# A change to a kernel

A Trainium2 kernel in Tile. Each change is traced through the code before it is run; then its result is given, and at the end why.

## The inputs

From the reference program:

~~~python
D_MODEL = 1024
BATCH = 1
SEQ = 256
DEPTH = 2
N_EVEN = (DEPTH + 1) // 2
N_ODD = DEPTH // 2
ALPHA = (2.0 * DEPTH) ** 0.25
BETA = (8.0 * DEPTH) ** -0.25
LN_EPS = 1e-5
POOL_WINDOWS = (2, 4, 8, 16)
POOL_GROUPS = len(POOL_WINDOWS)
POOL_CH = D_MODEL // 8
POOL_WIDTH = POOL_GROUPS * POOL_CH
HEAD_DIM = 64
N_Q_HEADS = D_MODEL // 128
N_KV_HEADS = 2
Q_GROUP = N_Q_HEADS // N_KV_HEADS
ATTN_WIDTH = N_Q_HEADS * HEAD_DIM
KV_WIDTH = N_KV_HEADS * HEAD_DIM
WINDOW = 128
BLOCK = 128
EVEN_IN = POOL_WIDTH + ATTN_WIDTH + 2 * KV_WIDTH
EVEN_MIX = POOL_WIDTH + ATTN_WIDTH
CHUNK = 128
SG_WIDTH = D_MODEL
SG_GROUPS = 8
SG_CH = SG_WIDTH // SG_GROUPS
D_FF = ((8 * D_MODEL // 3 + 127) // 128) * 128
N_EXPERTS = 8
TOP_K = 2
D_FF_EXPERT = 7 * D_MODEL // 2
kernel_name = "hybrid_pool_swa_gmlp_moe_deepnorm_adaln"
_first_inputs = setup_inputs
_narrow_inputs = setup_inputs
~~~

The reference program's inputs, by name, type and shape:

~~~text
x: float32 [1, 256, 1024]
c: float32 [1, 1024]
ada_w: float32 [2, 1024, 6144]
ada_b: float32 [2, 6144]
ln_g: float32 [2, 2, 1024]
ln_b: float32 [2, 2, 1024]
ev_w_in: float32 [1, 1024, 1280]
ev_pool_w: float32 [1, 4, 128, 128]
ev_pool_scale: float32 [1, 512]
ev_sink: float32 [1, 8]
ev_w_out: float32 [1, 1024, 1024]
od_w_in: float32 [1, 1024, 2048]
od_sg_ln_g: float32 [1, 1024]
od_sg_ln_b: float32 [1, 1024]
od_w_s: float32 [1, 8, 128, 128]
od_b_s: float32 [1, 8, 128]
od_w_out: float32 [1, 1024, 1024]
ffn_w_gate: float32 [1, 1024, 2816]
ffn_w_up: float32 [1, 1024, 2816]
ffn_w_down: float32 [1, 2816, 1024]
moe_w_router: float32 [1, 1024, 8]
moe_w_gate: float32 [1, 8, 1024, 3584]
moe_w_up: float32 [1, 8, 1024, 3584]
moe_w_down: float32 [1, 8, 3584, 1024]
~~~

## The kernel

This version passes the check below. Parts that the changes do not touch are left out, as marked.

~~~python
import math
import concourse.bass as bass
from concourse import masks, mybir
F32 = mybir.dt.float32
F32R = mybir.dt.float32r
I32 = mybir.dt.int32
AF = mybir.ActivationFunctionType
ALU = mybir.AluOpType
AX = mybir.AxisListType
P = 128
D = 1024
KD = D // P
S = 256
NT = S // P
ALPHA = (2.0 * 2) ** 0.25
EPS = 1e-5
DFF = 2816
NFB = DFF // P
FE = 3584
NFE = FE // 512
NE = 8
# ... lines 22 to 27 stand in the diff
RAW = "raw"
def trunk(*args, **kw):
    from contextlib import ExitStack
    with ExitStack() as es:
        trunk_(es, *args, **kw)
def trunk_(es, tc, stream, experts, blocks, x, xT, c, columns, ada_w, ln_g, ln_b, ev_w_in, pool_w, ev_sink, ev_w_out,
          od_w_in, od_sg_ln_g, od_sg_ln_b, w_sT, od_b_s, od_w_out, ffn_w_gate, ffn_w_up, ffn_w_down, out):
    nc = tc.nc
    V, A, G, T = nc.vector, nc.scalar, nc.gpsimd, nc.tensor
    QB = QW = nc.sync
    PSUM = bass.MemoryType.PSUM
    from contextlib import ExitStack
    ENG = mybir.EngineType
    es.enter_context(tc.manual_schedule(engines={ENG.SP}))
    in_order = es.enter_context(ExitStack())
# ... lines 43 to 49 stand in the diff
    last8 = pool("last8", 1)
    last4 = pool("last4", 1)
    sml = pool("sml", 2)
    w_in0 = ev_w_in[0]
    w_out0 = ev_w_out[0]
    expert_of = {0: 0}
    def cols(w, c0, n, k0=0, nk=KD):
        return w[k0 * P:(k0 + nk) * P, c0:c0 + n].reshape(nk, P, n).transpose(1, 0, 2)
    def rows(w, r0, nr=2):
        return w[r0:r0 + nr * P, :].reshape(nr, P, -1).transpose(1, 0, 2)
    def block(at, k):
        if isinstance(at, tuple):
# ... lines 62 to 66 left out
    def stack(ws):
        import numpy as np
        return np.stack(ws, 1)
    def wtile(dt, name):
        return wp.tile([P, 1024], dt, tag="w", name=name)
    class Stream:
# ... lines 73 to 93 left out
        def add(self, src, what=None, n=2):
            k = src.shape[1] // n
            self.units.append(range(len(self.halves), len(self.halves) + n))
            for i in range(n):
                self.put(src[:, i * k:(i + 1) * k], what)
        def put(self, src, what):
            self.halves.append(what)
            self.src.append((len(blocks), src.shape[1]))
            blocks.append(src)
        def add_expert(self, r, halves, what=None):
            self.units.append(range(len(self.halves), len(self.halves) + len(halves)))
            for i, k in halves:
                self.halves.append(what)
                self.src.append(((r, i), k))
        def load(self, place=None):
            src = block(*self.src[self.loaded])
            if place is None:
                place = wtile(F32, "raw")
                self.live += 1
            else:
                self.guests.add(self.loaded)
            raw = place.rearrange("p (k n) -> p k n", k=src.shape[1])
# ... lines 116 to 129 left out
        def step(self):
# ... lines 131 to 165 left out
        def soon(self, n, fn):
            self.todo.append((self.beats + n, fn))
# ... lines 168 to 173 left out
        def get(self):
            unit = self.units[self.gets]
            self.gets += 1
            self.flush(self.AGE)
            for i in unit:
                while i not in self.parts:
                    self.step()
                part = self.parts.pop(i)
                self.ready -= 1
                self.prefetch()
                if self.halves[i] == RAW:
                    for kk in range(part.shape[1]):
                        yield part[:, kk, :]
                    self.live -= i not in self.guests
                else:
                    hi, lo = part
                    for kk in range(hi.shape[1]):
                        yield hi[:, kk, :], lo[:, kk, :]
                    self.live -= 2
                if self.eager:
                    self.fill()
                self.beat()
    st = Stream()
# ... lines 197 to 199 left out
    def add_ada(l, part, kks):
        if (l, part) not in mod:
            mod[l, part] = cst.tile([P, KD], F32, name=f"mod{l}{part}")
        def work(kk, raw):
            i = l * 48 + part * 8 + kk
            V.tensor_tensor_reduce(raw[:, 0, :], raw[:, 0, :], cond, 1.0, adab[:, i:i + 1], ALU.mult, ALU.add,
                                   accum_out=mod[l, part][:, kk:kk + 1])
            if part in (2, 5) and kk % 4 == 3:
                st.late.append((st.gets, lambda: gate(kk // 4)))
        def gate(n):
            if n == 0:
                gates[l, part] = t4.tile([P, D], F32, tag="gt", name="gt")
            ps = psum_a[0]()
            for k in range(4):
                T.matmul(ps[:, k * P:(k + 1) * P], lhsT=mod[l, part][:, n * 4 + k:n * 4 + k + 1].to_broadcast([P, P]),
                         rhs=ident, start=True, stop=True)
            A.activation(gates[l, part][:, n * 512:(n + 1) * 512], ps, AF.Copy)
        for kk in kks:
# ... lines 218 to 222 left out
    for kk in range(KD):
        add_ada(0, 0, (kk,))
        add_ada(0, 1, (kk,))
        st.add(stack([w[kk] for w in w_qp]), RAW, 1)
        if kk % 4 == 0:
            st.add(cols(w_in0, 1024, 256, kk, 4), RAW, 1)
    n_in = len(st.halves)
    add_ada(0, 2, range(KD))
    for kk in range(KD):
        st.add(rows(w_out0, kk * P, 1), RAW, 1)
# ... lines 233 to 237 left out
    for g in range(NFB // 2 + 1):
        if g < NFB // 2:
            for i, w in enumerate((ffn_w_gate, ffn_w_up)):
                st.add(cols(w[0], g * 256, 256), None if g else RAW)
                for _ in range(ADA[g]):
                    add_ada(*rest.pop(0))
        if g:
            st.add(rows(ffn_w_down[0], g * 256 - 256))
    st.phase_end()
    for nh in range(2):
        for k0 in (0, 4):
            st.add(cols(od_w_in[0], D + nh * 512, 512, k0, 4), None if nh else RAW)
    for j in range(4):
        st.add(cols(od_w_in[0], j * 256, 256))
    for j in range(4):
        st.add(rows(od_w_out[0], j * 256))
        add_ada(*rest.pop(0))
    assert not rest
    st.phase_end()
# ... lines 257 to 269 stand in the diff
                st.add_expert(r, unit, RAW)
        else:
            unit = [half for k in ks for half in k]
# ... lines 273 to 279 stand in the diff
        if i > 0:
            expert_units(2, steps[i - 1])
    expert_units(2, steps[-1])
    st.phase_end()
    def mm3(ps, l, r, start, stop):
        T.matmul(ps, lhsT=l[0], rhs=r[0], start=start, stop=False)
        T.matmul(ps, lhsT=l[0], rhs=r[1], start=False, stop=False)
        T.matmul(ps, lhsT=l[1], rhs=r[0], start=False, stop=stop)
    oh0 = cst.tile([P, NT, P], F32, name="oh0")
    upto = oh0[:, 1, :]
    ident = cst.tile([P, P], F32, name="ident")
    masks.make_identity(nc, ident)
    ones = cst.tile([P, P], F32, name="ones")
    V.memset(ones, 1.0)
    mhalf = cst.tile([P, 1], F32, name="mhalf")
    V.memset(mhalf, -0.5)
    def bcast_row(row_ap, tag):
        bt = t4.tile([P, D], F32, tag=tag, name=tag, bufs=1)
        QB.dma_start(bt, row_ap.to_broadcast([P, D]))
        return bt
    psum_a = [None]
    def fold(ml, part, l, j, name):
        st.ensure(ada_end[ml, part + 1])
        sh, sc = mod[ml, part], mod[ml, part + 1]
        sa = cst.tile([P, KD], F32, name=name + "sa")
        sb = cst.tile([P, KD], F32, name=name + "sb")
        V.tensor_tensor(sa, lncol(0, l, j), sc, op=ALU.mult)
        V.tensor_tensor(sb, lncol(1, l, j), sc, op=ALU.mult)
        V.tensor_tensor(sb, sb, sh, op=ALU.add)
# ... lines 309 to 316 left out
    def rstd_of(mv):
        ve = sml.tile([P, 1], F32, tag="ve", name="ve")
        V.tensor_scalar(ve, mv[:, 1:2], EPS, None, op0=ALU.add)
        rs = sml.tile([P, 1], F32, tag="rs", name="rs")
        G.tensor_tensor(rs, ve, mhalf, op=ALU.pow)
        return mv[:, 0:1], rs
    def at_once(stages):
        for _ in stages:
            pass
    def affine_rows(l, j):
        return bcast_row(ln_g[l, j:j + 1, :], "lng"), bcast_row(ln_b[l, j:j + 1, :], "lnb")
    def next_x(z, rows):
        gr, br = rows
        for t in range(NT):
            xt[t] = t4.tile([P, D], F32, tag="x", name="x")
            V.tensor_tensor(xt[t], z[t], gr, op=ALU.mult)
            yield 3
            V.tensor_tensor(xt[t], xt[t], br, op=ALU.add)
            yield 3
    def select(pos, e, base, oh, small=False):
        for t in range(NT):
            dst, src = oh[:, t, :], slot
            if small:
                dst = dst.rearrange("p (b n) -> p b n", b=2)
                src = slot[:, 0:PLACES].unsqueeze(1).to_broadcast([P, 2, PLACES])
            V.tensor_scalar(dst, src, float(base), pos[:, t, e:e + 1], op0=ALU.add, op1=ALU.is_equal)
        return oh
    xt = [t4.tile([P, D], F32, tag="x", name=f"x{t}") for t in range(NT)]
    with ExitStack() as ph:
        ppool = lambda name, bufs, **kw: ph.enter_context(tc.tile_pool(name=name, bufs=bufs, **kw))
        t8 = ppool("t8", 1)
        slots = [(t8, "c"), (last8, "d"), (t8, "a"), (t8, "b")]
# ... lines 349 to 365 left out
        psy = ppool("psy", 4, space=PSUM)
        psa = ppool("psa", 4, space=PSUM)
# ... lines 368 to 373 left out
        attn = t4.tile([P, 4, S], F32, tag="gt", name="attn")
# ... lines 375 to 396 left out
        V.tensor_scalar(one_plus, one_plus, 1.0, None, op0=ALU.add)
# ... lines 398 to 411 left out
        st.AHEAD, st.AGE = 0, 99
# ... lines 413 to 417 left out
        held = last4.tile([P, 8, P], F32, tag="r", name="held")
# ... lines 419 to 427 left out
        def in_rows(kk):
            first, last = kk == 0, kk == KD - 1
# ... lines 430 to 452 left out
        for kk in range(KD):
# ... lines 454 to 458 left out
        st.ROOM = 12
# ... lines 460 to 520 left out
            o = hp.tile([P, 8, 64], F32, tag="hf", name="o")
# ... lines 522 to 529 left out
        def out_proj(src):
            y = [[psy.tile([P, 512], F32, tag="y", name="y") for _ in range(2)] for _ in range(NT)]
            yield y
            def add(ks, ts=range(NT)):
# ... lines 534 to 542 left out
            ws = list(zip(range(4, 8), list(st.get()) + list(st.get())))
# ... lines 544 to 567 left out
        ws = []
# ... lines 569 to 580 left out
        for kk in range(1, 4):
# ... lines 582 to 586 left out
        for kk in range(4, KD):
# ... lines 588 to 593 left out
        def norm_modulate(y, gt, mods, hf, use, split=True):
            z = [t4.tile([P, D], F32, tag="z", name="z", bufs=2) for _ in range(NT)]
            sa, sb = mods
            def stats(t):
                s6 = sml.tile([P, 2, 6], F32, tag="s6", name="s6")
                for h in range(2):
                    sl = slice(h * 512, h * 512 + 512)
# ... lines 601 to 622 left out
            for h in range(2):
                sl = slice(h * 512, h * 512 + 512)
# ... lines 625 to 630 left out
            for h in range(2):
                sl = slice(h * 512, h * 512 + 512)
# ... lines 633 to 639 left out
            hh, hl = (big([P, KD, S], F32R, name=n) for n in ("hh", "hl"))
# ... lines 641 to 646 left out
        hf = t8.tile([P, KD, S], F32, tag="a", name="hf")
        ws = [list(st.get()) for _ in range(2)]
        def gu_tile(t):
            ps = psa.tile([P, 2, S], F32, tag="a", name="psgu")
            for k in range(KD):
                for i in range(2):
                    T.matmul(ps[:, i, :], lhsT=hf[:, k, t * P:(t + 1) * P], rhs=ws[i][k], start=k == 0 and i == 0,
                             stop=k == KD - 1 and i == 1)
            gus.append(ps)
        def gu_act(t, ps):
            A.activation(gu0[:, t, :], ps[:, 0, :], AF.Silu)
            V.tensor_tensor(gu0[:, t, :], gu0[:, t, :], ps[:, 1, :], op=ALU.mult)
        gus = []
        z, h = norm_modulate(y, gates[0, 2], folded, hf, gu_tile)
# ... lines 661 to 664 left out
        y = [[psy.tile([P, 512], F32, tag="y", name="y") for _ in range(2)] for _ in range(NT)]
        acts = [big([P, 2, 2, S], F32R, name="acts") for _ in range(2)]
        NG = NFB // 2
        def ffn_gu(g):
            pss = [psa.tile([P, 2, S], F32, tag="a", name="psgu") for _ in range(2)]
            sg = hp.tile([P, 2, S], F32, tag="hf", name="sg")
            for i in range(2):
                for k, w in enumerate(st.get()):
# ... lines 673 to 678 left out
                if i == 0:
                    A.activation(sg, pss[0], AF.Silu)
            V.tensor_tensor(sg, sg, pss[1], op=ALU.mult)
            hi_lo(acts[g % 2][:, 0], acts[g % 2][:, 1], sg)
        def gu_turned():
            ps = psa.tile([P, 2, S], F32, tag="a", name="psT")
            for t in range(NT):
                for b in range(2):
                    T.transpose(ps[:, b, t * P:(t + 1) * P], gu0[:, t, b * P:(b + 1) * P], ident)
            hi_lo(acts[0][:, 0], acts[0][:, 1], ps)
        def ffn_down(g):
            act = [(acts[g % 2][:, 0, b, :], acts[g % 2][:, 1, b, :]) for b in range(2)]
            for b, w in enumerate(st.get()):
# ... lines 692 to 695 left out
        def ffn_down_last():
            units = [(acts[g % 2][:, :, b], w) for g in (NG - 2, NG - 1) for b, w in enumerate(list(st.get()))]
            for t in range(NT):
                for i, (act, w) in enumerate(units):
# ... lines 700 to 702 left out
        for g in range(1, NG):
            ffn_gu(g)
            if g == 1:
                at_once(next_x(z, affine_rows(0, 0)))
                earlier = cst.tile([P, NE, NE], F32, name="earlier")
                G.iota(earlier, pattern=[[1, NE], [-1, NE]], base=0, channel_multiplier=0, allow_small_or_imprecise_dtypes=True)
                G.tensor_scalar(earlier, earlier, 0.0, None, op0=ALU.is_gt)
                G.iota(upto, pattern=[[1, P]], base=0, channel_multiplier=-1, allow_small_or_imprecise_dtypes=True)
                G.tensor_scalar(upto, upto, 0.0, None, op0=ALU.is_ge)
                slot = cst.tile([P, P], F32, name="slot")
                G.iota(slot, pattern=[[1, P]], base=0, channel_multiplier=0, allow_small_or_imprecise_dtypes=True)
# ... lines 714 to 719 stand in the diff
            else:
                ffn_down(g - 1)
        ffn_down_last()
        st.AHEAD = 0
        sa, sb = fold(1, 0, 0, 1, "m1")
        ps2 = []
        hf = t8.tile([P, KD, S], F32, tag="b", name="hf")
        ws = list(st.get()) + list(st.get())
        def v_half(t):
            ps2.append(psa.tile([P, 512], F32, tag="a", name="psv"))
            for k, w in enumerate(ws):
                T.matmul(ps2[t], lhsT=hf[:, k, t * P:(t + 1) * P], rhs=w, start=k == 0, stop=k == KD - 1)
        z, h = norm_modulate(y, gates[0, 5], (sa, sb), hf, v_half)
        st.AHEAD = 8
        st.ROOM = 10
        st.prefetch()
        at_once(next_x(z, affine_rows(0, 1)))
        st.AGE = 99
        sg = big([P, 2, D], F32, name="sg")
        sgg, sgb = sg[:, 0, :], sg[:, 1, :]
        QB.dma_start(sgg, od_sg_ln_g[0:1, :].to_broadcast([P, D]))
        QB.dma_start(sgb, od_sg_ln_b[0:1, :].to_broadcast([P, D]))
        wsT = last4.tile([P, 8, P], F32, tag="r", name="wsT")
        QW.dma_start(wsT, w_sT)
        vn = [t4.tile([P, D], F32, tag="z", name="vn") for _ in range(NT)]
        s6s = [sml.tile([P, 2, 6], F32, tag="s6", name="s6") for _ in range(NT)]
        for n in range(2):
            if n:
                ps2 = [psa.tile([P, 512], F32, tag="a", name="psv") for _ in range(NT)]
                for u in range(2):
                    for k, w in enumerate(st.get()):
# ... lines 751 to 753 left out
            for t in range(NT):
                A.activation(vn[t][:, n * 512:(n + 1) * 512], ps2[t], AF.Gelu_apprx_tanh)
                V.bn_stats(s6s[t][:, n, :], vn[t][:, n * 512:(n + 1) * 512])
        for t in range(NT):
# ... lines 758 to 760 left out
            V.tensor_scalar(vn[t], vn[t], mu, rs, op0=ALU.subtract, op1=ALU.mult)
            V.tensor_tensor(vn[t], vn[t], sgg, op=ALU.mult)
            V.tensor_tensor(vn[t], vn[t], sgb, op=ALU.add)
        uT = big([P, KD, S], F32, name="uT")
        for u in range(4):
            if u == 3:
                st.AHEAD = 4
            ps = psa.tile([P, 2, S], F32, tag="a", name="psu")
            for k, w in enumerate(st.get()):
# ... lines 770 to 772 left out
            A.activation(uT[:, u * 2:u * 2 + 2, :], ps, AF.Gelu_apprx_tanh)
        ph_ = big([P, KD, S], F32R, name="ph_")
        pl_ = big([P, KD, S], F32R, name="pl_")
        for g in range(0, 8, 2):
            ps = psa.tile([P, 2, NT, P], F32, tag="a", name="pssv")
            for i in range(2):
                T.matmul(ps[:, i], lhsT=ident[0:8, g + i:g + i + 1].to_broadcast([8, P]),
                         rhs=bs.unsqueeze(1).to_broadcast([8, NT, P]), start=i == 0, stop=False)
# ... lines 781 to 784 left out
            pf = hp.tile([P, 2, S], F32, tag="hf", name="pf")
            V.tensor_tensor(pf, uT[:, g:g + 2, :], ps.rearrange("p g t n -> p g (t n)"), op=ALU.mult)
            hi_lo(ph_[:, g:g + 2, :], pl_[:, g:g + 2, :], pf)
        st.AHEAD = 8
        rows10 = affine_rows(1, 0)
        proj = out_proj((ph_, pl_))
        st.ROOM = 10
        y = next(proj)
        for _ in range(4):
            next(proj)
        st.ends.pop(0)
        st.AHEAD = 3
        at_once(proj)
        last = [None]
        def last8_half(n):
            if n == 0:
                last[0] = last8.tile([P, 2, D], F32, tag="d", name="guests")
            return last[0][:, n, :]
        st.extra = [lambda: last4.tile([P, D], F32, tag="r", name="guest"), lambda: last8_half(0), lambda: last8_half(1),
                    lambda: t4.tile([P, D], F32, tag="x", name="guest"), lambda: t4.tile([P, D], F32, tag="x", name="guest")]
        st.guest(2)
        st.ROOM = 4
# ... lines 807 to 810 left out
        st.AHEAD = 0
        ws = []
# ... lines 813 to 816 left out
        def dense(u, t):
            for kk in range(u * 4, u * 4 + 4):
                T.matmul(pg0[t], lhsT=hT[:, kk, t * P:(t + 1) * P], rhs=ws[kk], start=kk == 0, stop=kk == KD - 1)
        def tile_there(t):
            if t == 0:
                ws.extend(st.get())
# ... lines 823 to 827 left out
        z, _ = norm_modulate(y, gates[1, 2], (sa, sb), hT, tile_there, split=False)
        st.guest(2)
        lg = cst.tile([P, NT, NE], F32, name="lg")
        V.tensor_copy(lg, pslg[:, 0:NT * NE].rearrange("p (t e) -> p t e", t=NT))
        mask = cst.tile([P, NT, NE], F32, name="mask")
        table = cst.tile([P, 6, NE], F32, name="table")
        posm, gate, counts = table[:, 0:2, :], table[:, 2:4, :], table[:, 4, :]
        V.tensor_copy(table[:, 5, :], slot[:, 0:NE])
        rank = cst.tile([P, NT, NE], F32, name="rank")
        for t in range(NT):
            oth = lg[:, t:t + 1, :].to_broadcast([P, NE, NE])
            own = lg[:, t, :].unsqueeze(2).to_broadcast([P, NE, NE])
            gtr = sml.tile([P, NE, NE], F32, tag="gtr", name="gtr", bufs=1)
            eq = sml.tile([P, NE, NE], F32, tag="eq", name="eq", bufs=1)
            V.tensor_tensor(gtr, oth, own, op=ALU.is_gt)
            V.tensor_tensor(eq, oth, own, op=ALU.is_equal)
            V.tensor_tensor(eq, eq, earlier, op=ALU.mult)
            V.tensor_tensor(gtr, gtr, eq, op=ALU.add)
            V.tensor_reduce(rank[:, t, :], gtr, op=ALU.add, axis=AX.X)
        V.tensor_scalar(mask, rank, 2.0, None, op0=ALU.is_lt)
        mx = sml.tile([P, NT], F32, tag="mx", name="mx")
        V.tensor_reduce(mx, lg, op=ALU.max, axis=AX.X)
        V.tensor_tensor(gate, lg, mx.unsqueeze(2).to_broadcast([P, NT, NE]), op=ALU.subtract)
        st.AHEAD = 4
        st.prefetch()
        A.activation(gate, gate, AF.Exp)
        ps = psa.tile([P, 512], F32, tag="a", name="pspos")
# ... lines 855 to 859 left out
        V.tensor_tensor(posm, mask, ps[:, 0:NT * NE].rearrange("p (t e) -> p t e", t=NT), op=ALU.mult)
        V.tensor_scalar(posm, posm, -1.0, None, op0=ALU.add)
        V.tensor_copy(counts, ps[:, 2 * NE:3 * NE])
        V.tensor_tensor(gate, gate, mask, op=ALU.mult)
        sm = sml.tile([P, NT], F32, tag="sme", name="sme")
        V.tensor_reduce(sm, gate, op=ALU.add, axis=AX.X)
        V.reciprocal(sm, sm)
        V.tensor_tensor(gate, gate, sm.unsqueeze(2).to_broadcast([P, NT, NE]), op=ALU.mult)
        select(posm, 0, 0, oh0)
        ws.extend(st.get())
# ... lines 870 to 872 left out
        g0 = t4.tile([P, NT, 512], F32, tag="gt", name="g0")
        for t in range(NT):
            A.activation(g0[:, t, :], pg0[t], AF.Copy)
    with ExitStack() as ph:
        ppool = lambda name, bufs, **kw: ph.enter_context(tc.tile_pool(name=name, bufs=bufs, **kw))
        mA = ppool("mA", 1)
        mB = ppool("mB", 1)
        ma = ppool("ma", 2)
# ... lines 881 to 887 stand in the diff
            ps = pst.tile([P, 4, P], F32, tag="t", name="psg")
            for k in range(4):
                kk = q * 4 + k
                for t in range(NT):
                    T.matmul(ps[:, k, 0:n], lhsT=z[t][:, kk * P:(kk + 1) * P], rhs=oh[:, t, 0:n],
                             start=t == 0, stop=t == NT - 1)
            return ps[:, :, 0:n]
        def affine(dst, ps, q):
            for k in range(4):
                kk = q * 4 + k
                A.activation(dst[:, k, :], ps[:, k, :], AF.Identity, scale=sa[:, kk:kk + 1], bias=sb[:, kk:kk + 1])
        def expert_in(s, res):
            r = RANKS[s]
# ... lines 901 to 918 stand in the diff
                hf = m2.tile([P, 4, P], F32, tag="hf", name="hf")
                affine(hf, ps, q)
                yield 1
                A.activation(hh[:, sl, :], hf, AF.Copy)
                yield 1
                V.tensor_tensor(hl[:, sl, :], hf, hh[:, sl, :], op=ALU.subtract)
                yield 10
            if s == NE - 1:
                ungated, oh = oh, m1.tile([P, NT, P], F32, tag="oh", name="og", bufs=2)
# ... lines 928 to 938 stand in the diff
                st.soon(n, lambda: by_halves(stages))
        halves_of = [slice(b * PLACES, (b + 1) * PLACES) for b in range(2)]
        def up_gate(step, h, ps):
            s, fs = step
            if RANKS[s] not in SMALL:
                for u in range(2):
                    for k, w in enumerate(st.get()):
                        kk = u * 4 + k
                        mm3(ps, sl2(h, lambda a: a[:, kk, :]), w, kk == 0, kk == KD - 1)
                return
            ws = st.get()
            for kk in range(0, KD, 2):
                if len(fs) == 2:
                    w = [next(ws) for _ in range(4)]
                    pairs = [(w[k], w[2 + k]) for k in range(2)]
                else:
                    w = [next(ws) for _ in range(2)]
                    pairs = [(w[k][:, 0:S], w[k][:, S:2 * S]) for k in range(2)]
                for k, pair in enumerate(pairs):
                    for rows_, w in zip(halves_of, pair):
# ... lines 959 to 964 stand in the diff
            small = RANKS[s] in SMALL
            n = 2 if small and len(fs) == 1 else 4
            for k in range(n):
                T.transpose(ps[:, k, :], act[:, k * P:(k + 1) * P], ident)
            ah = ma.tile([P, 4, P], F32 if small else F32R, tag="ah", name="ah")
            al = None if small else ma.tile([P, 4, P], F32R, tag="al", name="al")
            res[:] = ah, al
            yield 1
            A.activation(ah[:, 0:n, :], ps[:, 0:n, :], AF.Copy)
            if not small:
# ... lines 975 to 981 stand in the diff
            elif small:
                ws = st.get()
                for kk in range(4):
                    pair = [next(ws) for _ in range(2)]
                    for n in range(2):
# ... lines 987 to 992 stand in the diff
                for u in range(2):
                    for k, w in enumerate(st.get()):
                        kk = u * 2 + k
                        for n in range(2):
                            mm3(y[n], sl2(aT, lambda a: a[:, kk, :]), sl2(w, lambda a: a[:, n * 512:(n + 1) * 512]),
# ... lines 998 to 1007 stand in the diff
        def expert_out(y, res):
# ... lines 1009 to 1014 stand in the diff
                V.tensor_tensor(yf[:, sl], y[n], gt[:, sl], op=ALU.mult)
                yield 1
# ... lines 1017 to 1033 stand in the diff
                    yield 1
        def load_raw(r, i, k):
            raw_units[0] += 1
            if raw_units[0] % 2:
                w2 = last8.tile([P, 2, D], F32, name="w2", tag="d")
                ws = [w2[:, i, :] for i in range(2)]
            else:
                ws = [mp.tile([P, D], F32, name="w2", tag="hl") for mp in (mA, mB)]
            raw = []
            for half, w in enumerate(ws):
                src = block((r, i + half), k)
                w = w.rearrange("p (k n) -> p k n", k=k)
                nc.sync.dma_start(w, src)
                raw += [w[:, j, :] for j in range(k)]
            return raw
        raw_units = [0]
        def overflow(r, base):
            oh = select(pos_by, r, base, m1.tile([P, NT, P], F32, tag="oh", name="oh", bufs=2))
# ... lines 1052 to 1058 stand in the diff
                    ps = psa.tile([P, 512], F32, tag="a", name="ps2")
                    for k0 in (0, 4):
                        r_ = load_raw(r, f * 12 + w * 4 + k0 // 2, 2)
# ... lines 1062 to 1068 stand in the diff
                for k in range(4):
                    T.transpose(ps[:, k, :], act[:, k * P:(k + 1) * P], ident)
                aT = m2.tile([P, 4, P], F32, tag="hf", name="aT2")
                A.copy(aT, ps)
                if f == NFE - 1:
                    for n in range(2):
                        r_ = load_raw(r, f * 12 + 8 + n * 2, 2)
                        for kk in range(4):
                            T.matmul(y[n], lhsT=aT[:, kk, :], rhs=r_[kk], start=False, stop=kk == 3)
                    continue
                for u in range(2):
                    r_ = load_raw(r, f * 12 + 8 + u * 2, 1)
                    for k in range(2):
                        kk = u * 2 + k
                        for n in range(2):
                            T.matmul(y[n], lhsT=aT[:, kk, :], rhs=r_[k][:, n * 512:(n + 1) * 512],
                                     start=f == 0 and kk == 0, stop=False)
            yf = mB.tile([P, D], F32, tag="hh", name="yf2")
            for n in range(2):
                sl = slice(n * 512, n * 512 + 512)
                V.tensor_tensor(yf[:, sl], y[n], gt[:, sl], op=ALU.mult)
            ps = pst.tile([P, 512], F32, tag="t", name="pso2")
            for t in range(NT):
                T.transpose(ps[:, t * P:(t + 1) * P], oh[:, t, :], ident)
            ohT = m1.tile([P, S], F32, tag="oh", name="ohT2", bufs=2)
            A.copy(ohT, ps[:, 0:S])
            at_once(scatter(r, ohT, (yf,)))
# ... lines 1096 to 1101 stand in the diff
        def sort():
            key = sml.tile([P, NE], F32, tag="key", name="key", bufs=1)
            V.tensor_copy(key, counts)
            V.memset(key[:, 0:1], -1.0)
            oth, own = key.unsqueeze(1).to_broadcast([P, NE, NE]), key.unsqueeze(2).to_broadcast([P, NE, NE])
            less = sml.tile([P, NE, NE], F32, tag="gtr", name="less", bufs=1)
            eq = sml.tile([P, NE, NE], F32, tag="eq", name="eq", bufs=1)
            V.tensor_tensor(less, oth, own, op=ALU.is_lt)
            V.tensor_tensor(eq, oth, own, op=ALU.is_equal)
            yield 1
            V.tensor_tensor(eq, eq, earlier, op=ALU.mult)
            V.tensor_tensor(less, less, eq, op=ALU.add)
            order = sml.tile([P, NE], F32, tag="order", name="order", bufs=1)
            V.tensor_reduce(order, less, op=ALU.add, axis=AX.X)
            yield 1
            V.tensor_tensor(eq, order.unsqueeze(1).to_broadcast([P, NE, NE]), slot[:, 0:NE].unsqueeze(2).to_broadcast([P, NE, NE]),
                            op=ALU.is_equal)
            for i in range(6):
                V.tensor_tensor(less, eq, table[:, i, :].unsqueeze(1).to_broadcast([P, NE, NE]), op=ALU.mult)
                V.tensor_reduce(by_rank[:, i, :], less, op=ALU.add, axis=AX.X)
                if i % 2:
                    yield 1
            over = sml.tile([1, NE + 1], F32, tag="over", name="over", bufs=1)
            V.tensor_tensor(over[:, 0:NE], by_rank[0:1, 4, :], places[0:1, :], op=ALU.subtract)
# ... lines 1126 to 1129 left out
        by_halves(sort())
        prev = None
        for i, step in enumerate(steps):
            s, fs = step
            final = i == len(steps) - 1
            if fs[0] == 0 and s > 0:
                cur = nxt
            if step == (0, (2,)):
                for r in range(1, NE):
                    expert_of[r] = nc.values_load(found[:, r:r + 1], engines=[ENG.SP], min_val=0, max_val=NE - 1)
            if (3 in fs) and s + 1 < NE:
                nxt = [None, None]
                by_halves(expert_in(s + 1, nxt))
# ... lines 1143 to 1148 stand in the diff
            if (s, fs[0]) == (3, 0):
# ... lines 1150 to 1172 stand in the diff
                    by_halves(expert_out(y, ys))
                    st.soon(10, lambda a=(RANKS[pstep[0]], pohT, ys): by_halves(scatter(*a)))
            prev = (step, aT, ohT)
        while st.todo:
            st.beat()
# ... lines 1178 to 1189 stand in the diff
            down_half(step, aT, y, n)
            V.tensor_tensor(yf[n], y[n], gt[:, halves[n]], op=ALU.mult)
        mus = [None] * NT
        def summed_up(t, n):
            ps = total[n][t]
            T.matmul(ps, lhsT=ohT[:, t * P:(t + 1) * P], rhs=yf[n], start=False, stop=True)
            V.bn_stats(s6[t][:, n, :], ps)
            if n == 1:
# ... lines 1198 to 1200 left out
                if t == 0:
                    G.tensor_scalar(nb, mu, -1.0, rs, op0=ALU.mult, op1=ALU.mult)
        nb = sml.tile([P, 1], F32, tag="nb", name="nb")
        for n in range(2):
            for t in range(NT):
                T.matmul(total[n][t], lhsT=ident, rhs=yacc[t][:, halves[n]], start=True, stop=False)
# ... lines 1207 to 1211 left out
        for t, (mu, rs) in enumerate(mus):
            for n in (1, 0):
                o = ma.tile([P, 512], F32, tag=("ah", "al")[n], name="o")
                src, dst = total[n][t], out[0, t * P:(t + 1) * P, halves[n]]
                if t == 0 and n == 1:
                    A.activation(o, src, AF.Identity, scale=rs, bias=nb)
                    G.tensor_tensor(o, o, lng[:, halves[n]], op=ALU.mult)
                    G.tensor_tensor(o, o, lnb[:, halves[n]], op=ALU.add)
                    A.dma_start(dst, o)
                else:
                    V.scalar_tensor_tensor(src, src, mu, lng[:, halves[n]], op0=ALU.subtract, op1=ALU.mult)
                    V.scalar_tensor_tensor(o, src, rs, lnb[:, halves[n]], op0=ALU.mult, op1=ALU.add)
# ... lines 1224 to 1227 left out
def kernel(**inputs):
# ... lines 1229 to 1234 left out
    for name in _SMALL:
        a = np.ascontiguousarray(inputs[name])
        arrays[f"in_{name}"] = a
        args[name] = nc.dram_tensor(f"in_{name}", a.shape, mybir.dt.from_np(a.dtype), kind="ExternalInput").ap()
    def laid_out(name, a):
        arrays[f"in_{name}"] = np.ascontiguousarray(a)
        args[name] = nc.dram_tensor(f"in_{name}", a.shape, F32, kind="ExternalInput").ap()
# ... lines 1242 to 1271 left out
~~~

## The check

Each version is built for the chip and then run in the instruction-level simulator with its race detector on. The run must end, and the outputs must be finite and agree with the reference within bounds. A version can fail by a data race, a semaphore race, a deadlock, NaN or inf, wrong values, a read of memory that it has not written, or a refusal by the build. The simulator fills memory that was never written with NaN and refuses most reads of bytes that still belong to an earlier tile. Tile gives a tile its slot at its first write; tiles of one tag take their slots in the order in which the code first writes them, while other ready work may be reordered; a deadlock over slots is found when the kernel is built.

## Change 1, to the kernel above

~~~diff
--- before.py
+++ after.py
@@ -22,6 +22,8 @@
 RANKS = (0, 1, 7, 6, 2, 5, 4, 3)
 SMALL = (1, 2, 3)
 PLACES = 64
+MIDDLE = (4, 5, 6, 7)
+MORE = 32
 EXPERT = 12 * NFE
 WINDOWS = (2, 4, 8, 16)
 BIG = 1e33
@@ -43,7 +45,7 @@
     engines = {ENG.DVE, ENG.PE, ENG.Activation, ENG.Pool}
     in_order.enter_context(tc.manual_schedule(engines=engines))
     pool = lambda name, bufs, **kw: es.enter_context(tc.tile_pool(name=name, bufs=bufs, **kw))
-    NW = 34
+    NW = 30
     wp = pool("wp", NW)
     cst = pool("cst", 1)
     t4 = pool("t4", 2)
@@ -257,13 +259,17 @@
     def expert_units(stage, step):
         s, fs = step
         r = RANKS[s]
+        if r in MIDDLE and stage < 2:
+            if stage == 0:
+                st.add_expert(r, [(f * 12 + w * 4 + u, 2) for u in range(4) for w in range(2) for f in fs], RAW)
+            return
         if stage < 2:
             ks, what = [[(f * 12 + stage * 4 + u, 2) for u in range(4)] for f in fs], None
         elif fs[-1] == NFE - 1:
             ks, what = [[(fs[0] * 12 + 8 + n * 2 + u, 2) for u in range(2)] for n in range(2)], None
         else:
             ks, what = [[(f * 12 + 8 + u, 1) for u in range(4)] for f in fs], None
-        if r in SMALL:
+        if r in SMALL or r in MIDDLE:
             if len(fs) == 2:
                 ks = [[half for pair in zip(*ks) for half in pair]]
             for unit in ks:
@@ -273,7 +279,7 @@
             for u in range(2):
                 st.add_expert(r, unit[u * 2:u * 2 + 2], RAW if (s, fs[0], stage) == (0, 0, 0) else what)
     steps = [(s, fs) for s in range(NE) for fs in
-             (((0, 1), (2, 3), (4, 5), (6,)) if RANKS[s] in SMALL else [(f,) for f in range(NFE)])]
+             (((0, 1), (2, 3), (4, 5), (6,)) if RANKS[s] in SMALL + MIDDLE else [(f,) for f in range(NFE)])]
     for i, step in enumerate(steps):
         for stage in range(2):
             expert_units(stage, step)
@@ -714,6 +720,7 @@
                 places = cst.tile([P, NE], F32, name="places")
                 G.memset(places, float(P))
                 G.memset(places[:, SMALL[0]:SMALL[-1] + 1], float(PLACES))
+                G.memset(places[:, MIDDLE[0]:MIDDLE[-1] + 1], float(PLACES + MORE))
             if g == NG - 1:
                 st.ends.pop(0)
                 st.AHEAD, st.ROOM = 2, 9
@@ -881,7 +888,7 @@
         m2 = ppool("m2", 2)
         m1 = ppool("m1", 1)
         psa = ppool("psa2", 2, space=PSUM)
-        psy = ppool("psy2", 2, space=PSUM)
+        psy = ppool("psy2", 3, space=PSUM)
         pst = ppool("pst2", 2, space=PSUM)
         yacc = xt
         def gather(oh, q, n=P):
@@ -901,18 +908,22 @@
             small = r in SMALL
             oh = select(pos_by, r, 0, m1.tile([P, NT, P], F32, tag="oh", name="oh", bufs=2), small) if s else oh0
             here = (mA, mB)[s % 2]
-            if small:
-                h = here.tile([P, KD, PLACES], F32, tag="hh", name="hs")
+            middle = r in MIDDLE
+            n = PLACES if small else PLACES + MORE if middle else P
+            if small or middle:
+                h = here.tile([P, KD, n], F32, tag="hh", name="hs")
             else:
                 h = hh, hl = tuple(here.tile([P, KD, P], F32R, tag=n, name=n) for n in ("hh", "hl"))
             ohT = m1.tile([P, S], F32 if s == NE - 1 else F32R, tag="ohT", name="ohT", bufs=2)
-            res[:] = h, ohT
+            if middle:
+                ohM = m1.tile([P, 2, S], F32R, tag="ohM", name="ohM", bufs=2)
+            res[:] = h, (ohT, ohM) if middle else ohT
             yield 10
             for q in range(2):
                 sl = slice(q * 4, q * 4 + 4)
-                ps = gather(oh, q, PLACES if small else P)
+                ps = gather(oh, q, n)
                 yield 1
-                if small:
+                if small or middle:
                     affine(h[:, sl, :], ps, q)
                     yield 10
                     continue
@@ -928,11 +939,25 @@
                 for t in range(NT):
                     V.tensor_scalar(oh[:, t, :], ungated[:, t, :], gate_by[:, t, r:r + 1], None, op0=ALU.mult)
                 yield 2
+            if middle:
+                oh = select(pos_by, r, 0, m1.tile([P, NT, P], F32, tag="oh", name="oh", bufs=2), True)
+                more = m1.tile([P, NT, P], F32, tag="oh", name="more", bufs=2)
+                for t in range(NT):
+                    V.tensor_scalar(more[:, t, :].rearrange("p (b n) -> p b n", b=4),
+                                    slot[:, PLACES:PLACES + MORE].unsqueeze(1).to_broadcast([P, 4, MORE]), 0.0,
+                                    pos_by[:, t, r:r + 1], op0=ALU.add, op1=ALU.is_equal)
+                yield 2
             ps = pst.tile([P, 512], F32, tag="t", name="pso")
             for t in range(NT):
                 T.transpose(ps[:, t * P:(t + 1) * P], oh[:, t, :], ident)
+            if middle:
+                for t in range(NT):
+                    T.transpose(ps[:, S + t * P:S + (t + 1) * P], more[:, t, :], ident)
             yield 1
             A.activation(ohT, ps[:, 0:S], AF.Copy)
+            if middle:
+                for n in range(2):
+                    A.activation(ohM[:, n, :], ps[:, S:2 * S], AF.Copy, scale=quarters[:, n:n + 1])
         def by_halves(stages):
             n = next(stages, None)
             if n:
@@ -959,6 +984,44 @@
                         T.matmul(ps[rows_, 0:w.shape[-1]], lhsT=h[:, kk + k, :], rhs=w, start=kk + k == 0, stop=kk + k == KD - 1)
             for _ in ws:
                 pass
+        def both(step, h, pg, pu, pm):
+            s, fs = step
+            ws = st.get()
+            for kk in range(0, KD, 2):
+                w = [next(ws) for _ in range(4 * len(fs))]
+                for k in range(2):
+                    if len(fs) == 2:
+                        g, u = (w[k], w[2 + k]), (w[4 + k], w[6 + k])
+                    else:
+                        g, u = ((a[:, 0:S], a[:, S:2 * S]) for a in (w[k], w[2 + k]))
+                    n = g[0].shape[-1]
+                    flags = dict(start=kk + k == 0, stop=kk + k == KD - 1)
+                    for ps, pair in ((pg, g), (pu, u)):
+                        for rows_, a in zip(halves_of, pair):
+                            T.matmul(ps[rows_, 0:n], lhsT=h[:, kk + k, 0:PLACES], rhs=a, **flags)
+                    for b, a in enumerate(u + g):
+                        T.matmul(pm[b * MORE:(b + 1) * MORE, 0:n], lhsT=h[:, kk + k, PLACES:], rhs=a, **flags)
+            for _ in ws:
+                pass
+        def act_T_both(step, act, actm, res):
+            n = 2 if len(step[1]) == 1 else 4
+            ah = ma.tile([P, 4, P], F32, tag="ah", name="ah")
+            am = ma.tile([P, 4, 2 * MORE], F32, tag="al", name="am")
+            res[:] = ah, am
+            ps = pst.tile([P, 4, P], F32, tag="t", name="psT")
+            for k in range(n):
+                T.transpose(ps[:, k, :], act[:, k * P:(k + 1) * P], ident)
+            yield 1
+            A.activation(ah[:, 0:n, :], ps[:, 0:n, :], AF.Copy)
+            ps = pst.tile([P, 4, 2 * MORE], F32, tag="t", name="psTm")
+            for k in range(n):
+                T.transpose(ps[:, k, :], actm[0:2 * MORE, k * P:(k + 1) * P], ident[0:2 * MORE, 0:2 * MORE])
+            yield 1
+            V.tensor_copy(am[:, 0:n, :], ps[:, 0:n, :])
+        def down_more(am, k, b, w, y, first, last):
+            for n, a in w:
+                q = b * 2 + n
+                T.matmul(y[q * MORE:(q + 1) * MORE, :], lhsT=am[:, k, b * MORE:(b + 1) * MORE], rhs=a, start=first, stop=last)
         def act_T(step, act, res):
             s, fs = step
             ps = pst.tile([P, 4, P], F32, tag="t", name="psT")
@@ -975,7 +1038,7 @@
                 V.tensor_tensor(al, ps, ah, op=ALU.subtract)
         def down(step, aT, y):
             s, fs = step
-            small = RANKS[s] in SMALL
+            small = RANKS[s] in SMALL + MIDDLE
             if fs[-1] == NFE - 1:
                 for n in range(2):
                     down_half(step, aT, y, n)
@@ -987,6 +1050,10 @@
                         for rows_, w in zip(halves_of, pair):
                             T.matmul(y[n][rows_, :], lhsT=aT[0][:, kk, rows_], rhs=w[:, n * 512:(n + 1) * 512],
                                      start=fs[0] == 0 and kk == 0, stop=False)
+                    if RANKS[s] in MIDDLE:
+                        for b, w in enumerate(pair):
+                            down_more(aT[1], kk, b, [(n, w[:, n * 512:(n + 1) * 512]) for n in range(2)], y[2],
+                                      fs[0] == 0 and kk == 0, False)
                 for _ in ws:
                     pass
             else:
@@ -998,10 +1065,13 @@
                                 fs[0] == 0 and kk == 0, False)
         def down_half(step, aT, y, n):
             ws = list(st.get())
-            if RANKS[step[0]] in SMALL:
+            if RANKS[step[0]] in SMALL + MIDDLE:
                 for k in range(2):
                     for b, rows_ in enumerate(halves_of):
                         T.matmul(y[n][rows_, :], lhsT=aT[0][:, k, rows_], rhs=ws[b * 2 + k], start=False, stop=k == 1)
+                    if RANKS[step[0]] in MIDDLE:
+                        for b in range(2):
+                            down_more(aT[1], k, b, [(n, ws[b * 2 + k])], y[2], False, k == 1)
             else:
                 for k, w in enumerate(ws):
                     mm3(y[n], sl2(aT, lambda a: a[:, k, :]), w, False, k == 3)
@@ -1009,6 +1079,9 @@
             yhl = last8.tile([P, 2, D], F32R, tag="d", name="yhl")
             yh, yl = yhl[:, 0, :], yhl[:, 1, :]
             res[:] = yh, yl
+            if len(y) == 3:
+                yq = m1.tile([P, 2, 512], F32R, tag="yq", name="yq")
+                res.append(yq)
             sls = [slice(n * 512, n * 512 + 512) for n in range(2)]
             yf = last4.tile([P, D], F32, tag="r", name="yf")
             for n, sl in enumerate(sls):
@@ -1017,17 +1090,27 @@
             for sl in sls:
                 A.activation(yh[:, sl], yf[:, sl], AF.Copy)
                 yield 1
+            if len(y) == 3:
+                ym = m2.tile([P, 512], F32, tag="hf", name="ym")
+                V.tensor_tensor(ym, y[2], gtm, op=ALU.mult)
+                yield 1
+                A.activation(yq[:, 0, :], ym, AF.Copy)
             for sl in sls:
                 V.tensor_tensor(yl[:, sl], yf[:, sl], yh[:, sl], op=ALU.subtract)
                 yield 1
+            if len(y) == 3:
+                V.tensor_tensor(yq[:, 1, :], ym, yq[:, 0, :], op=ALU.subtract)
         def scatter(r, ohT, ys):
             for t in range(NT):
                 for n in range(2):
                     sl = slice(n * 512, n * 512 + 512)
                     ps = pst.tile([P, 512], F32, tag="t", name="pssc")
-                    for i, yy in enumerate(ys):
-                        T.matmul(ps, lhsT=ohT[:, t * P:(t + 1) * P], rhs=yy[:, sl], start=i == 0,
-                                 stop=i == len(ys) - 1)
+                    oT, oM = ohT if isinstance(ohT, tuple) else (ohT, None)
+                    ops = [(oT, yy[:, sl]) for yy in ys[:2]]
+                    if oM is not None:
+                        ops += [(oM[:, n, :], ys[2][:, i, :]) for i in range(2)]
+                    for i, (l, yy) in enumerate(ops):
+                        T.matmul(ps, lhsT=l[:, t * P:(t + 1) * P], rhs=yy, start=i == 0, stop=i == len(ops) - 1)
                     yield 1
                     V.scalar_tensor_tensor(yacc[t][:, sl], ps, gate_by[:, t, r:r + 1], yacc[t][:, sl],
                                            op0=ALU.mult, op1=ALU.add)
@@ -1052,7 +1135,7 @@
             h2 = mA.tile([P, KD, P], F32, tag="hh", name="h2")
             for q in range(2):
                 affine(h2[:, q * 4:q * 4 + 4, :], gather(oh, q), q)
-            y = [psa.tile([P, 512], F32, tag="b", name="y2") for _ in range(2)]
+            y = [psy.tile([P, 512], F32, tag="y", name="y2") for _ in range(2)]
             for f in range(NFE):
                 gu = []
                 for w in range(2):
@@ -1062,7 +1145,7 @@
                         for k in range(4):
                             T.matmul(ps, lhsT=h2[:, k0 + k, :], rhs=r_[k], start=k0 + k == 0, stop=k0 + k == KD - 1)
                     gu.append(ps)
-                act = m2.tile([P, 512], F32, tag="act", name="act2")
+                act = m2.tile([P, 512], F32, tag="act", name="act2", bufs=3)
                 A.activation(act, gu[0], AF.Silu)
                 V.tensor_tensor(act, act, gu[1], op=ALU.mult)
                 ps = pst.tile([P, 4, P], F32, tag="t", name="psT2")
@@ -1096,6 +1179,11 @@
         gt = gates[1, 5]
         cur = [None, None]
         at_once(expert_in(0, cur))
+        quarters = cst.tile([P, 2], F32, name="quarters")
+        for q in range(4):
+            for n in range(2):
+                G.memset(quarters[q * MORE:(q + 1) * MORE, n:n + 1], float(q % 2 == n))
+        gtm = cst.tile([P, 512], F32, name="gtm")
         by_rank = cst.tile([P, 6, NE], F32, name="by_rank")
         pos_by, gate_by = by_rank[:, 0:2, :], by_rank[:, 2:4, :]
         found = cst.tile([1, NE + 1], I32, name="found")
@@ -1143,6 +1231,10 @@
             if step == (0, (5,)):
                 cnt = nc.values_load(found[:, NE:NE + 1], min_val=0, max_val=S)
                 by_halves(next_x(z, rows10))
+            if step == (0, (4,)):
+                for q in range(4):
+                    A.activation(gtm[q * MORE:(q + 1) * MORE, :], gt[q * MORE:(q + 1) * MORE, q % 2 * 512:q % 2 * 512 + 512],
+                                 AF.Copy)
             if (s, fs[0]) == (1, 2):
                 for t in range(NT):
                     A.activation(xt[t], xt[t], AF.Copy, scale=ALPHA)
@@ -1150,23 +1242,34 @@
                 lng, lnb = affine_rows(1, 1)
             h, ohT = cur
             aT = [None, None]
-            n = 256 if RANKS[s] in SMALL and len(fs) == 1 else 512
+            n = 256 if RANKS[s] in SMALL + MIDDLE and len(fs) == 1 else 512
             pg = psa.tile([P, 512], F32, tag="a", name="pg")
-            pu = psa.tile([P, 512], F32, tag="b", name="pu")
+            pu = psa.tile([P, 512], F32, tag="b", name="pu", bufs=1)
             if i == 0:
                 for t in range(NT):
                     T.matmul(pg, lhsT=oh0[:, t, :], rhs=g0[:, t, :], start=t == 0, stop=t == NT - 1)
+            elif RANKS[s] in MIDDLE:
+                pm = psa.tile([P, 512], F32, tag="a", name="pm")
+                both(step, h, pg, pu, pm)
             else:
                 up_gate(step, h, pg)
-            act = m2.tile([P, 512], F32, tag="act", name="act")
+            act = m2.tile([P, 512], F32, tag="act", name="act", bufs=3)
             A.activation(act[:, 0:n], pg[:, 0:n], AF.Silu)
-            up_gate(step, h, pu)
-            V.tensor_tensor(act[:, 0:n], act[:, 0:n], pu[:, 0:n], op=ALU.mult)
-            st.soon(1 if final else 2 if n == 256 else 6, lambda step=step, act=act, aT=aT: by_halves(act_T(step, act, aT)))
+            if RANKS[s] in MIDDLE:
+                actm = m2.tile([P, 512], F32, tag="act", name="actm", bufs=3)
+                half = slice(0, 2 * MORE)
+                A.activation(actm[half, 0:n], pm[2 * MORE:, 0:n], AF.Silu)
+                V.tensor_tensor(act[:, 0:n], act[:, 0:n], pu[:, 0:n], op=ALU.mult)
+                V.tensor_tensor(actm[half, 0:n], actm[half, 0:n], pm[half, 0:n], op=ALU.mult)
+                st.soon(2 if n == 256 else 4, lambda step=step, act=act, actm=actm, aT=aT: by_halves(act_T_both(step, act, actm, aT)))
+            else:
+                up_gate(step, h, pu)
+                V.tensor_tensor(act[:, 0:n], act[:, 0:n], pu[:, 0:n], op=ALU.mult)
+                st.soon(1 if final else 2 if n == 256 else 6, lambda step=step, act=act, aT=aT: by_halves(act_T(step, act, aT)))
             if prev is not None:
                 pstep, paT, pohT = prev
                 if pstep[1][0] == 0:
-                    y = [psy.tile([P, 512], F32, tag="y", name="y") for _ in range(2)]
+                    y = [psy.tile([P, 512], F32, tag="y", name="y") for _ in range(3 if RANKS[pstep[0]] in MIDDLE else 2)]
                 down(pstep, paT, y)
                 if pstep[1][-1] == NFE - 1:
                     ys = [None, None]
@@ -1178,12 +1281,12 @@
         in_order.close()
         with tc.If(cnt > 0):
             for r in range(NE):
-                for base in (PLACES, PLACES + P) if r in SMALL else (P,):
+                for base in (PLACES, PLACES + P) if r in SMALL else (PLACES + MORE, PLACES + MORE + P) if r in MIDDLE else (P,):
                     overflow(r, base)
         es.enter_context(tc.manual_schedule(engines=engines))
         step, aT, ohT = prev
         halves = [slice(n * 512, n * 512 + 512) for n in range(2)]
-        yf = [m2.tile([P, 512], F32, tag="act", name="yf") for _ in range(2)]
+        yf = [m2.tile([P, 512], F32, tag="act", name="yf", bufs=3) for _ in range(2)]
         s6 = [sml.tile([P, 2, 6], F32, tag="s6", name="s6") for _ in range(NT)]
         total = [[pool_.tile([P, 512], F32, tag=tag, name="total") for _ in range(NT)] for pool_, tag in ((pst, "t"), (psa, "a"))]
         def last_half(n):
~~~

### Trace

1. Hunks in order.
- Constants: `MIDDLE = (4, 5, 6, 7)`, `MORE = 32`.
- `NW` 34 to 30: the tag "w" ring loses four [128,1024] F32 slots, 16 KiB per partition.
- `expert_units`: a middle rank gets one RAW unit at stage 0 holding gate and up, nothing at stage 1, and small-style down units; `steps` pairs the f blocks.
- `places[:, 4:8]` becomes 96.
- PSUM: `psy2` goes from 2 to 3 buffers; tag "b" of `psa2` becomes `bufs=1`.
- `expert_in`: h of 96 columns, `ohM` [P,2,256], tiles `oh` and `more` in tag "oh".
- `both`, `act_T_both`, `down_more`: `pm` in tag "a", `am` in tag "al", `y[2]` in tag "y".
- `expert_out` and `scatter`: `yq`, `ym`, and two extra matmuls.
- `overflow`: `y2` moves from `psa` tag "b" to `psy` tag "y"; `act2` bufs 3.
- `quarters` and `gtm` constants.
- Main loop: `pm`, `actm`, three y tiles for a middle rank.
- Tail: overflow bases 96 and 224; `yf` with `bufs=3`.

2. Do the streamed weights match `both`? The unit order is u, then w, then f, each half giving two k rows. For two f, eight values arrive per kk pair: gate f0 k0,k1, gate f1 k0,k1, up f0 k0,k1, up f1 k0,k1. `g, u = (w[k], w[2 + k]), (w[4 + k], w[6 + k])` agrees at kk=0, kk=4 and kk=6. For (6,), four values: gate k0,k1, up k0,k1, split at column 256, so n=256. The orders agree, and `get` takes halves singly, so four are held at a time against 30 slots.

3. Does `pm` hold the right quadrants? `for b, a in enumerate(u + g)` writes up f0, up f1, gate f0, gate f1 to partitions 0, 32, 64, 96. `A.activation(actm[half, 0:n], pm[2 * MORE:, 0:n], AF.Silu)` reads gate at 64–127 into 0–63; the multiply then reads up at 0–63. M is 32, so each start flag clears exactly its own quadrant. For `pg` and `pu`, 64 output rows cover two whole quadrants. No accumulation group is wiped.

4. Down path. `am[:, k, b * MORE:(b + 1) * MORE]` is half b transposed; its output quadrant is q = 2b+n. The start flag holds only for fs[0]==0 and kk==0, once per quadrant; the stop falls in `down_half` at k==1 once for each (b, n). `gtm` quadrant q holds gt columns from `q % 2 * 512`, matching n. `quarters[q, n]` is 1 where q%2==n, so `ohM[:, n, :]` keeps only those rows, and both b halves sum in the scatter. The arithmetic is consistent.

5. Who writes the new names first? `quarters` is set before the loop, and the first middle expert enters at s=2. `gtm` is written at step (0,(4,)), before any middle `expert_out`. `act_T_both` fills `am[:, 0:2]` when n=2, and `down_half` reads k 0 and 1 only. No unwritten byte is read here.

6. Tag "act" with three slots: step j writes act, actm; step j+1 writes act (third slot), then actm, which needs act of step j freed. The transposes of step j are queued by `st.soon(4, ...)` and run during the beats of the next `both`, which takes 16 halves. So the code issues them before that write, provided a beat is counted per half as printed in `get`.

7. PSUM total: "a" 2 + "b" 1 + "y" 3 + "t" 2 = 8 banks, the eight the Trainium skill gives per partition. SBUF: 16 KiB is freed; `ohM` 4 KiB, `yq` 4 KiB, `gtm` 2 KiB and one act slot 2 KiB come back, so about 12 KiB.

8. Who holds tag "y" when `overflow` runs? The last expert is s=7 with `RANKS[7]` = 3, in SMALL. Its steps are (0,1), (2,3), (4,5), (6,). At step (7,(2,3)), pstep is (7,(0,1)), so `y = [psy.tile(...) for _ in range(3 if ... else 2)]` makes two tiles, and `down(pstep, paT, y)` writes both. At step (7,(6,)) pstep is (7,(4,5)), which adds to them. The loop ends with (7,(6,)) still owed.

9. That remainder stands after the If: `step, aT, ohT = prev`, then in `last_half` `down_half(step, aT, y, n)` and `V.tensor_tensor(yf[n], y[n], gt[:, halves[n]], op=ALU.mult)`. So both tiles have readers and writers behind the block `with tc.If(cnt > 0):`. Their slots cannot be released before it.

10. Inside the block: `y = [psy.tile([P, 512], F32, tag="y", name="y2") for _ in range(2)]`. Three slots, two held by the last expert, one free (the three tiles of rank 4 at s=6 were read by its `expert_out`, which precedes the end of the loop). At f=0, kk=0 the matmul with n=0 takes the free slot for y2[0]. The matmul with n=1 needs a slot for y2[1]. Candidates: y[0] and y[1] of the last expert, freed after the If; y2[0], whose last reader is the `yf2` multiply after all seven f, which follows y2[1]'s first write. None can come free.

11. Could the later `down_half` be moved ahead of the block to free them? An If is scheduled as one discrete unit, whose contents do not interleave with outside instructions. The tail stands after it, under a new `manual_schedule` entered afterwards, and its matmuls into `total` read `yacc`, which the block's scatters alter. `y` itself carries no data dependence on the block, so a hoist would need the scheduler to carry PE work back over control flow and out of the written order; no printed line asks for that. Before the change, `y2` lay in `psa` tag "b" with two slots, whose only other user `pu` had been read by then, so no cycle existed. Whether cnt is 0 at run time does not matter: the slots are assigned at build.

12. Remaining places: tag "oh" with two slots carries three tiles in a middle `expert_in`; the gather reads the first before `more` is written, so it frees. `total` uses tags "t" and "a", two each, with no holder left.

13. Forecast: the slot cycle on tag "y" is met at build, on every input, ahead of any numerical question: 2 held + 2 wanted against 3. The stream and quadrant arithmetic otherwise holds up. The expected result is a deadlock found when the kernel is built.

Verdict before the run: it deadlocks (chance of passing: 6 in 100).

### Result

The version deadlocked.

~~~text
DeadlockException: Deadlock detected!
Tile y2_9102 (needed by I-9071, BassTileConditionalBlock from kernel.py::1282) is waiting for a slot of tag 'y' of pool 'psy2' (bufs=3); only 2 of that tag's slots are held (by y_8874, y_8875), but this control-flow block can't start until as many are free as its body uses.
If the tiles on a line above must be live at the same time, raise bufs= for their tag or give some of them another tag.
  line 1357, in kernel: with tile.TileContext(nc) as tc:
~~~

## Trying a fix

Steps 8 to 10 found this fault: y_8874 and y_8875 are the last expert's pair, and y2_9102 belongs to the block at line 1282. A fourth "y" bank does not exist, so y2 takes "b" and one "a", while the up product moves to "t".

~~~diff
--- before.py
+++ after.py
@@ -1136,9 +1136,9 @@
             for q in range(2):
                 affine(h2[:, q * 4:q * 4 + 4, :], gather(oh, q), q)
-            y = [psy.tile([P, 512], F32, tag="y", name="y2") for _ in range(2)]
+            y = [psa.tile([P, 512], F32, tag="b", name="y2", bufs=1), psa.tile([P, 512], F32, tag="a", name="y2")]
             for f in range(NFE):
                 gu = []
                 for w in range(2):
-                    ps = psa.tile([P, 512], F32, tag="a", name="ps2")
+                    ps = (psa, pst)[w].tile([P, 512], F32, tag=("a", "t")[w], name="ps2")
                     for k0 in (0, 4):
                         r_ = load_raw(r, f * 12 + w * 4 + k0 // 2, 2)
~~~

The block no longer asks for tag "y". Its peak becomes "b" 1, "a" 2 (one y2 and the gate) and "t" 2 (the up product and psT2), all free when it starts; PSUM stays at eight banks. Each next gate needs only the previous gate's slot, released by Silu. The risk is a cycle inside the freely scheduled block, or a numerical or lifetime fault that the build stop hid. Chance of passing: 80 in 100.

The patched version passed the check.

The pass confirms that the block's slots can be assigned once it asks for none of tag "y". The patch cures the fault and keeps the change whole. It gives up room inside `overflow`: one "a" slot is left for the gate product, and the up product shares "t" with `psT2`. The output does not show whether `cnt` exceeded 0, so the block's arithmetic may be untested; the patched version was not run on a chip. The check asked for no further edit.

## Why change 1 failed

By the message's own wording, this conditional block can't start until as many slots of tag "y" are free as its body uses, so tiles live across the block and not used in it count against `bufs` together with those inside it. The loop's last y pair is read only in the tail. Before the change `y2` used two "b" slots, whose loop user `pu` had been read; the change cut that tag to `bufs=1` and moved the pair to "y".

On a chip. The build stops while the instructions are being ordered, so no program exists and nothing reaches a chip.

The trace in hindsight. The forecast was right, by the right cause. Steps 8 to 10 decided it. Step 10's "The matmul with n=0 takes the free slot for y2[0]" is false: by the message the block cannot start until as many slots are free as its body uses, so with one free the body takes none. The count's conclusion stands: two held leave one of three, fewer than the body uses. The result settles step 11's open doubt: the tail was not hoisted ahead of the block. Step 6 places the transposes too late: after `st.soon(4, ...)` the same turn of the loop runs `down(pstep, paT, y)`, whose `get` also beats once per half, so they begin to come due there, ahead of the next `both`; and a `both` for (6,) takes 8 halves, not 16. The order that step 6 argues for still stands. Steps 6 and 12 lean partly on left-out lines about beats and earlier users. The patched version keeps the unit order, quadrant and scatter code of steps 2 to 5, which its pass bears out in the simulator.

To carry over. When a change alters the tag of a tile inside a conditional block, a tag's `bufs`, or what is live across the block, look for tiles of the tag that are live across the block and not used in it; if there are any, add them to all the tiles of the tag that its body uses, and compare the sum with `bufs`.
